# A change to a kernel

A Trainium2 kernel in raw Bass. Each change is traced through the code before it is run; then its result is given, and at the end why.

## The inputs

From the reference program:

~~~python
D_MODEL = 1024
BATCH = 1
SEQ = 1024
DEPTH = 1
D_MIX = D_MODEL
D_POOL = D_MIX // 2
POOL_WINDOWS = (2, 4, 8, 16)
N_POOL_GROUPS = len(POOL_WINDOWS)
POOL_GROUP = D_POOL // N_POOL_GROUPS
HEAD_DIM = 64
D_ATTN = D_MIX - D_POOL
N_HEADS = D_ATTN // HEAD_DIM
N_KV_HEADS = 2
GQA_GROUP = N_HEADS // N_KV_HEADS
D_KV = N_KV_HEADS * HEAD_DIM
WINDOW = 128
BLOCK = 128
IN_WIDTHS = (D_POOL, D_POOL, D_ATTN, D_KV, D_KV, D_ATTN)
D_IN = sum(IN_WIDTHS)
EPS = 1e-6
NEG_INF = -1e30
CHUNK = 64
Q_BLOCK = 128
H_FOX = 8
H_CHK = 8
W_FOX = H_FOX * HEAD_DIM
W_CHK = H_CHK * HEAD_DIM
LEFT_CHUNKS = 8
MAX_REL = 128
N_REL = 2 * MAX_REL + 1
N_BRANCH = 2
D_FF = 4 * D_MODEL
NEG = -1e30
N_IN = 3 * W_FOX + H_FOX + 3 * W_CHK + N_BRANCH * D_MODEL
SPLITS = tuple(np.cumsum([W_FOX, W_FOX, W_FOX, H_FOX, W_CHK, W_CHK, W_CHK]).tolist())
_drawn_inputs = setup_inputs
def setup_inputs(seed=0):
    out = dict(first_inputs(seed))
    for name, value in second_inputs(seed + 1).items():
        if name != "x":
            out[name + "_2"] = value
    return out
def setup_inputs(seed=0):
    import zlib
    import numpy as np
    out = dict(_drawn_inputs(seed))
    spreads = {}
    factors = {'attn_sinks': 5.432,
     'norm1_2': 8.0,
     'rel_bias_2': 3.264,
     'norm2_2': 3.597,
     'final_norm_2': 2.673}
    for name, (base, spread) in spreads.items():
        noise = np.random.default_rng([zlib.crc32(name.encode()), seed]).standard_normal(out[name].shape)
        drawn = base * np.exp(spread * noise) if base else spread * noise
        out[name] = __import__('jax').numpy.asarray(drawn.astype(out[name].dtype))
    for name, factor in factors.items():
        out[name] = (out[name] * factor).astype(out[name].dtype)
    return out
~~~

## The kernel

This version passes the check below. Parts that the changes do not touch are left out, as marked.

~~~python
import concourse.bass as bass
from concourse import mybir
from contextlib import ExitStack
F32 = mybir.dt.float32
F32R = mybir.dt.float32r
ALU = mybir.AluOpType
ACT = mybir.ActivationFunctionType
EPS = 1e-6
NEG = -1e30
BIG = 3.0e38
H = 512
ROUNDS = 4
class Shared(float):
    pass
class Step:
    __slots__ = ("shared", "stream", "value", "cost", "emit", "after", "begin", "done", "urgency", "late")
    def __init__(self, stream, value, cost, emit, after):
        self.stream, self.value, self.cost, self.emit, self.after = stream, value, cost, emit, after
        self.begin = self.done = None
        self.shared = isinstance(cost, Shared)
        self.urgency = stream.urgency
class Stream:
    def __init__(self, plan, engine, name, urgency, unit=1, slack=0):
        self.engine, self.name, self.urgency, self.unit = engine, name, urgency, unit
        self.slack = slack
        self.steps = []
        self.sem = plan.scope.enter_context(plan.nc.semaphore(name))
        plan.streams.append(self)
    def __call__(self, cost, emit, *after):
        flat, todo = [], list(after)
        while todo:
            a = todo.pop(0)
            if isinstance(a, (list, tuple)):
                todo = list(a) + todo
            elif a is not None:
                flat.append(a)
        s = Step(self, self.unit * (len(self.steps) + 1), cost, emit, flat)
        self.steps.append(s)
        return s
class Plan:
    def __init__(self, nc, scope):
        self.nc, self.scope = nc, scope
        self.streams = []
    def merge(self):
        steps = [s for st in self.streams for s in st.steps]
        for s in steps:
            s.late = s.urgency
        best = None
        for n in range(ROUNDS):
            queues = self.forward(n > 0)
            end = max(s.done for s in steps if s.stream.unit == 1)
            if best is None or end < best[0]:
                best = (end, queues)
            self.backward(queues, end)
        return best[1]
    def backward(self, queues, end):
        users = {}
        last = {}
        for e, q in queues.items():
            for i, s in enumerate(q):
                users.setdefault(s, [])
                if i + 1 < len(q) and e == "tensor":
                    users[s].append((q[i + 1], 0))
                elif s.value < s.stream.unit * len(s.stream.steps):
                    users[s].append((s.stream.steps[s.value // s.stream.unit], 0))
                for d in s.after:
                    users.setdefault(d, []).append((s, delay(d.stream.engine, e) + s.stream.slack))
        for s in sorted(users, key=lambda s: -s.begin):
            done = min([u.late - gap for u, gap in users[s]], default=end)
            s.late = done - (s.cost + 2500 if s.stream.unit == 16 else s.cost)
    def forward(self, ranked):
        queues = {e: [] for e in ("tensor", "vector", "scalar", "gpsimd", "sync")}
        free = dict.fromkeys(queues, 0.0)
        by = {e: [s for s in self.streams if s.engine == e] for e in queues}
        at = {s.name: 0 for s in self.streams}
        wire = port = 0.0
        left = sum(len(s.steps) for s in self.streams)
        for s in self.streams:
            for st in s.steps:
                st.begin = st.done = None
        while left:
            best = None
            for e, streams in by.items():
                mine = None
                for s in streams:
                    i = at[s.name]
                    if i >= len(s.steps):
                        continue
                    st = s.steps[i]
                    if any(d.done is None for d in st.after):
                        continue
                    t = free[e]
                    for d in st.after:
                        t = max(t, d.done + delay(d.stream.engine, e) + s.slack)
                    if st.shared:
                        t = max(t, port - 130)
                    rank = st.late if ranked else st.urgency
                    if mine is None or (t, rank) < mine[:2]:
                        mine = (t, rank, s.name, st, s)
                if mine and (best is None or mine[0] < best[0]):
                    best = (mine[0], e, mine[3], mine[4])
            if best is None:
                stuck = [(s.name, at[s.name], [(d.stream.name, d.value) for d in s.steps[at[s.name]].after
                                               if d.done is None])
                         for s in self.streams if at[s.name] < len(s.steps)]
                raise ValueError("no step can begin: %r" % stuck[:12])
            t, e, st, s = best
            st.begin = t
            if st.shared:
                port = t + st.cost
            if s.unit == 16:
                wire = max(wire, t + 1600) + st.cost
                st.done = wire + 900
                free[e] = t + 60
            else:
                st.done = t + st.cost
                free[e] = st.done
            at[s.name] += 1
            queues[e].append(st)
            left -= 1
        return queues
    def emit(self, engine, queue):
        seen = {}
        for st in queue:
            for d in st.after:
                if seen.get(d.stream.name, 0) < d.value:
                    engine.wait_ge(d.stream.sem, d.value)
                    seen[d.stream.name] = d.value
            st.emit(engine).then_inc(st.stream.sem, st.stream.unit)
def delay(source, sink):
    return 260 if sink == "tensor" else 200 if source == "tensor" or source == sink else 140
class Ring:
    def __init__(self, n):
        self.n, self.next, self.users = n, 0, [[] for _ in range(n)]
    def take(self):
        i = self.next % self.n
        self.next += 1
        old, self.users[i] = self.users[i], []
        return i, old
    def free(self, i, *steps):
        self.users[i] = [s for s in steps if s is not None]
def dve(n):
    return 75 + 1.04 * n
def dve2(n):
    return Shared(125 + 0.52 * n)
def act(n):
    return 95 + 0.83 * n
def dve_shared(n):
    return Shared(75 + 1.04 * n)
def act_exp(n):
    return 280 + 0.83 * n
def pool(n):
    return Shared(280 + 0.9 * n)
def pool2(n):
    return Shared(250 + 2.05 * n)
def two_block_kernel(nc, xt, w1, wo1, w2, wfa, wba, wbb, wo2, wup, wdn, poolw, vec, alibi, relb,
                     consts, out):
    G_PRE, G_POST, G_N1, G_N2, G_FIN, PSC, SINK, FB, RELC = 0, 8, 16, 24, 32, 40, 44, 52, 60
    x1d = nc.dram_tensor("x1_scratch", (2, 128, 8, H), F32, kind="Internal").ap()
    oad = nc.dram_tensor("oa_scratch", (4, 128, 1024), F32, kind="Internal").ap()
    obd = nc.dram_tensor("ob_scratch", (4, 128, 1024), F32, kind="Internal").ap()
    gd = nc.dram_tensor("gate_scratch", (16, 128, 1024), F32, kind="Internal").ap()
    cd = nc.dram_tensor("c_scratch", (64, 128), F32, kind="Internal").ap()
    x2d = nc.dram_tensor("x2_scratch", (2, 128, 8, H), F32, kind="Internal").ap()
    fd = nc.dram_tensor("f_scratch", (7, 128, 14, H), F32, kind="Internal").ap()
    fsd = nc.dram_tensor("fs_scratch", (2, 128, 4, H), F32, kind="Internal").ap()
    with ExitStack() as scope:
        P = Plan(nc, scope)
        def sb(stack, name, shape, dt=F32):
            return stack.enter_context(nc.sbuf_tensor(name, shape, dt))
        def region(*groups):
# ... lines 172 to 182 left out
            sb(scope, "hold_%d" % len(holds), [128, size // 4], F32)
            holds.append(size)
        named, holds = {}, []
        cst = sb(scope, "cst", [128, 256])
        vc = sb(scope, "vc", [128, 68])
        sm = sb(scope, "sm", [128, 96])
        region([("Hh", [128, 2, 8, H], F32R)])
        region([("Hl", [128, 2, 8, H], F32R)])
        Hh, Hl = named["Hh"], named["Hl"]
        Wh = sb(scope, "Wh", [128, 2, 1024], F32R)
        Wl = sb(scope, "Wl", [128, 2, 1024], F32R)
        Wr = sb(scope, "Wr", [128, 3, 1024])
        region([("xa", [128, 2, 8, H], F32)],
# ... lines 196 to 222 left out
        T = named
        xa, C, y, xb, xe = T["xa"], T["C"], T["y"], T["xb"], T["xe"]
        acc, hb = T["acc"], T["hb"]
        def ps(name):
            return scope.enter_context(nc.psum_tensor(name, [128, H], F32))
        S = [ps("S%d" % i) for i in range(2)]
        TB = [ps("T%d" % i) for i in range(2)]
        PV = ps("PV")
        DB = [ps("D%d" % i) for i in range(3)]
        s_ring, t_ring, d_ring, pv_ring = Ring(2), Ring(2), Ring(3), Ring(1)
        ident = cst[:, 0:128]
        ones = cst[:, 128:256]
# ... lines 235 to 237 left out
        pe_qk = Stream(P, "tensor", "pe_qk", 3, slack=400)
        pe = Stream(P, "tensor", "pe_dense", 4)
        pe_warm = Stream(P, "tensor", "pe_warm", 9)
        a_norm = Stream(P, "scalar", "act_norm", 0)
# ... lines 242 to 266 left out
        def dma(stream, dst, src, kb, *after):
            return stream(kb * 1024 / 360.0, lambda e: e.dma_start(dst, src), *after)
        def once(name, dst, src, kb, *after, urgency=1):
            return dma(Stream(P, "sync", name, urgency, 16), dst, src, kb, *after)
        raw_ring, w_ring = Ring(3), Ring(2)
        on_pool = [False]
        def split(src, dst_hi, dst_lo, waits, *loads_after, rows=1):
            r, old = raw_ring.take()
            dst = Wr[:, r, :] if rows == 1 else Wr[:, r, :].rearrange("p (n c) -> p n c", n=rows)
            ld = dma(d_w[r], dst, src, 512, old, *loads_after)
            hi = a_w(act(1024), lambda e: e.copy(dst_hi, Wr[:, r, :]), ld, waits)
            sub = g_w if on_pool[0] else v_w
            lo = sub(pool2(1024) if on_pool[0] else dve_shared(1024), lambda e: e.tensor_tensor(
                dst_lo, Wr[:, r, :], dst_hi.bitcast(F32), ALU.subtract), hi, waits)
            raw_ring.free(r, hi, lo)
            return hi, lo
        def weights(src, rows=1):
            w, old = w_ring.take()
            hi, lo = split(src, Wh[:, w, :], Wl[:, w, :], old, rows=rows)
            return w, hi, lo
        def mm_group(out_ap, terms, waits, cost):
            n = len(terms)
            last = None
            for i in range(0, n, 4):
                part = terms[i:i + 4]
                def emit(e, part=part, i=i):
                    for j, (st, mv, _) in enumerate(part):
                        m = e.matmul(out_ap, st, mv, start=(i + j == 0), stop=(i + j == n - 1))
                    return m
                need = [s for t in part for s in t[2]]
                last = pe(cost * len(part), emit, waits if i == 0 else None, need)
            return last
        def product(wslot, hi, lo, kcount, koff, mh, ml, ready, n=H):
            d, old = d_ring.take()
            wh = lambda k: Wh[:, wslot, (koff + k) * 128:(koff + k + 1) * 128]
            wl = lambda k: Wl[:, wslot, (koff + k) * 128:(koff + k + 1) * 128]
            ks = k_order if kcount == 8 else range(kcount)
            terms = [(wh(k), mh(k), ready(k)[0:1] + [hi]) for k in ks]
            terms += [(wh(k), ml(k), ready(k)) for k in ks]
            terms += [(wl(k), mh(k), [lo]) for k in ks]
            return d, mm_group(DB[d][:, 0:n], terms, old, 227 * n // H)
        k_order = list(range(8))
        h_ready = [[None] * 8 for _ in range(2)]
        h_users = [None, None]
        def proj(job, half):
            w, hi, lo = job
            d, t = product(w, hi, lo, 8, 0, lambda k: Hh[:, half, k, :], lambda k: Hl[:, half, k, :],
                           lambda k: h_ready[half][k])
            h_users[half] = t
            return d, t
        later = []
        def flush():
            while later:
                later.pop(0)[1]()
        def run_jobs(order, evac):
            for src, key, halves in order:
                job = weights(src)
                for half in halves:
                    d, t = proj(job, half)
                    w_ring.free(job[0], t)
                    for x in later:
                        x[0] -= 1
                    while later and later[0][0] <= 0:
                        later.pop(0)[1]()
                    f = evac(key, half, d, t)
                    if f:
                        later.append(list(f))
        def split_to(hi_ap, lo_ap, src, n, waits, after, pool_lo):
            hi = a_norm(act(n), lambda e: e.copy(hi_ap, src), after, waits)
            lo = (g_w if pool_lo else v_nlo)(pool2(n) if pool_lo else dve_shared(n), lambda e: e.tensor_tensor(
                lo_ap, src, hi_ap.bitcast(F32), ALU.subtract), hi, after)
            return hi, lo
        c_ld = once("dma_cst", cst[:, :], consts[:, 0:256], 128, urgency=0)
        loaded = once("dma_vec", vc[:, :], vec, 34, urgency=-1)
        nsink = v_norm(dve(8), lambda e: e.tensor_scalar(sm[:, 0:8], vc[:, SINK:SINK + 8], -1.0, None, ALU.mult), loaded)
        hsc = v_norm(dve(4), lambda e: e.tensor_scalar(sm[:, 8:12], vc[:, PSC:PSC + 4], 0.5, None, ALU.mult), loaded)
        n_warm = 30
        z = g_n(500, lambda e: e.memset(vt[:, :], 0.0))
        for i in range(n_warm):
            warm = pe_warm(430 if i < 12 else 215, lambda e: e.matmul(S[0][:, 0:128], vt[:, 0:128], vt[:, 0:128], start=True, stop=True), z)
        vt_free = [warm]
        s_ring.free(0, warm)
        mhalf = g_n(300, lambda e: e.memset(sm[:, 12:16], -0.5))
        ms_t = sb(scope, "ms_t", [128, 8])
        rs_t = sb(scope, "rs_t", [128, 8])
        acc_free = [[], []]
        hb_ring = Ring(3)
        every = slice(0, H)
        def squares(half, k, src, ready, cs=every):
            part, x, n = acc[:, half, cs], src[:, half, k, cs], cs.stop - cs.start
            if k == 0:
                s = a_sq(act(n), lambda e: e.activation(part, x, ACT.Square), ready, acc_free[half])
            else:
                i, old = hb_ring.take()
                s = a_sq(act(n), lambda e: e.activation(hb[:, i, cs], x, ACT.Square), ready, old)
                s = v_sq(dve_shared(n), lambda e: e.tensor_tensor(part, part, hb[:, i, cs], ALU.add), s, acc_free[half])
                hb_ring.free(i, s)
            acc_free[half] = [s]
        def rstd(half, cs=every, bank=PV, old=None):
            old = pv_ring.take()[1] if old is None else old
            b0, b1 = cs.start // 128, cs.stop // 128
            ms, rs = ms_t[:, half * 4 + b0:half * 4 + b1], rs_t[:, half * 4 + b0:half * 4 + b1]
            def sums(e):
                for b in range(b0, b1):
                    m = e.matmul(bank[:, b:b + 1], acc[:, half, b * 128:(b + 1) * 128], ones[:, 0:1],
                                 start=True, stop=True)
                return m
            a = pe_norm((b1 - b0) * 112 + 350, sums, acc_free[half], old, c_ld)
            b = v_norm(100, lambda e: e.tensor_scalar(ms, bank[:, b0:b1], 1.0 / 1024, EPS, ALU.mult, ALU.add), a)
            c = g_n(1050, lambda e: e.tensor_tensor(rs, ms, sm[:, 12:12 + b1 - b0], ALU.pow), b, mhalf)
            dg = acc[:, half, cs].rearrange("p (b t) -> p b t", b=b1 - b0)
            d = v_norm(dve_shared(cs.stop - cs.start), lambda e: e.tensor_tensor(
                dg, ident.unsqueeze(1).broadcast_to([128, b1 - b0, 128]),
                rs.unsqueeze(2).broadcast_to([128, b1 - b0, 128]), ALU.mult), c)
            f = pe_norm(1.68 * (cs.stop - cs.start), lambda e: e.matmul(
                bank[:, cs], ones, acc[:, half, cs], start=True, stop=True), d)
            acc_free[half] = [f]
            return f
        def to_h(half, k, src, gcol, rs, waits):
            i, old = hb_ring.take()
            a = v_norm(dve(H) + 50, lambda e: e.scalar_tensor_tensor(
                hb[:, i, :], src[:, half, k, :], vc[:, gcol + k:gcol + k + 1], PV[:, :], ALU.mult, ALU.mult),
                rs, old, norm_in, loaded)
            hi = a_norm(act(H), lambda e: e.copy(Hh[:, half, k, :], hb[:, i, :]), a, waits)
            lo = v_nlo(dve_shared(H), lambda e: e.tensor_tensor(Hl[:, half, k, :], hb[:, i, :],
                                                          Hh[:, half, k, :].bitcast(F32), ALU.subtract), hi, waits)
            hb_ring.free(i, hi, lo)
            h_ready[half][k] = [hi, lo]
            return a, lo
        norm_in = []
# ... lines 397 to 410 left out
        for half in range(2):
            v_sq.urgency = 4 * half
            for c in range(4):
                for k in (2 * c, 2 * c + 1):
                    squares(half, k, xa, xl[half][c])
                    g = vc[:, G_PRE + k:G_PRE + k + 1]
                    hi = a_x[half](act(H) + 130, lambda e, k=k, g=g, half=half: e.activation(
                        Hh[:, half, k, :], xa[:, half, k, :], ACT.Copy, scale=g), xl[half][c], loaded)
                    lo = v_x[half](dve_shared(H), lambda e, k=k, g=g, half=half: e.scalar_tensor_tensor(
                        Hl[:, half, k, :], xa[:, half, k, :], g, Hh[:, half, k, :].bitcast(F32), ALU.mult, ALU.subtract), hi)
                    h_ready[half][k] = [hi, lo]
            rs = rstd(half)
            rsb_ready[half] = a_norm(act(H), lambda e, half=half: e.copy(rsb[:, half, :], PV[:, :]), rs)
# ... lines 424 to 427 left out
        def scaled(half, d, t):
            return v_ev(dve(H), lambda e: e.tensor_tensor(DB[d][:, :], DB[d][:, :], rsb[:, half, :], ALU.mult), t,
                        rsb_ready[half])
        def cols(half):
            return slice(half * H, half * H + H)
        def q_evac(QQ, half, d, t, waits):
            cs, bank = cols(half), DB[d]
            h0 = a_ev(act(H), lambda e: e.activation(QQ(0)[0:64, cs], bank[0:64, :], ACT.Copy, scale=0.125), t, waits)
            h1 = a_ev(act(H), lambda e: e.activation(QQ(1)[64:128, cs], bank[64:128, :], ACT.Copy, scale=0.125), t)
            l0 = v_ev(dve(H), lambda e: e.scalar_tensor_tensor(
                QQ(0)[64:128, cs], bank[0:64, :], 0.125, QQ(0)[0:64, cs].bitcast(F32), ALU.mult, ALU.subtract), h1)
            l1 = v_ev(dve(H), lambda e: e.scalar_tensor_tensor(
                QQ(1)[0:64, cs], bank[64:128, :], 0.125, QQ(1)[64:128, cs].bitcast(F32), ALU.mult, ALU.subtract), h1)
            d_ring.free(d, l1)
            return [h1, l1]
        def k_evac(K, kset, half, d, t, waits):
            cs, bank = cols(half), DB[d]
            r = [slice(0, 64), slice(64, 128)]
            for h in range(2):
                hi = a_ev(act(H), lambda e, h=h: e.copy(K[r[h], h, 0, cs], bank[r[h], :]), t, waits)
            ends = [hi]
            for h in range(2):
                lo = v_ev(dve(H), lambda e, h=h: e.tensor_tensor(
                    K[r[h], h, 1, cs], bank[r[h], :], K[r[h], h, 0, cs].bitcast(F32), ALU.subtract), hi)
                ends.append(lo)
                ends.append(dma(d_k[kset][half][h], K[r[1 - h], h, :, cs].bitcast(F32), K[r[h], h, :, cs].bitcast(F32),
                                256, lo, waits))
            d_ring.free(d, lo)
            return ends
        def v_copy(d, t, scale=None):
            if scale is not None:
                a = v_ev(dve(H), lambda e: e.tensor_tensor(vt[:, :], DB[d][:, :], rsb[:, scale, :], ALU.mult), t,
                         rsb_ready[scale], vt_free[0])
            else:
                a = a_ev(act(H), lambda e: e.copy(vt[:, :], DB[d][:, :]), t, vt_free[0])
            d_ring.free(d, a)
            return a
        def v_evac(V, half, ready, waits):
            d, old = d_ring.take()
            def tr(e):
                for b in range(4):
                    m = e.transpose(DB[d][:, b * 128:b * 128 + 128], vt[:, b * 128:b * 128 + 128], ident)
                return m
# ... lines 471 to 485 left out
        def sm_row(i):
            return 32 + 16 * i
# ... lines 488 to 496 left out
            def qk(e):
                for hh in range(2):
                    o = S[si][:, hh * 256 + lo_col:hh * 256 + 256]
                    q = QQs[:, qt % 3, hh, b * 128:b * 128 + 128]
                    ks = slice(b * 128 + 128 - n, b * 128 + 128)
                    e.matmul(o, q, Ks[:, g, 0, ks], start=True, stop=False)
                    m = e.matmul(o, q, Ks[:, g, 1, ks], start=False, stop=True)
                return m
# ... lines 505 to 524 left out
        def swa_back(row):
# ... lines 526 to 531 left out
            def tr(e):
                for kb in kbs:
                    for hh in range(2):
                        m = e.transpose(TB[ti][:, kb * 256 + hh * 128:kb * 256 + hh * 128 + 128],
                                        SPs[:, pi, hh, kb * 128:kb * 128 + 128], ident)
                return m
# ... lines 538 to 544 left out
            t_ring.free(ti, lo)
            _, pvold = pv_ring.take()
            def pv(e):
                todo = [(kb, p) for kb in kbs for p in (ph, pl)]
                for i, (kb, p) in enumerate(todo):
                    m = e.matmul(PV[:, 0:256], Vs[:, g, b - 1 + kb, :], p[:, kb * 256:kb * 256 + 256],
                                 start=(i == 0), stop=(i == len(todo) - 1))
                return m
# ... lines 553 to 565 left out
        def attention1(qt):
            for b in range(8):
                swa_back(swa_front(qt, b))
        tg_ring = Ring(2)
        def silu2(d, t):
            i, old = tg_ring.take()
            a = a_ev(act(H), lambda e: e.activation(tg[:, i, :], DB[d][:, :], ACT.Tanh, scale=0.5), t, old)
            s = v_ev(dve(H), lambda e: e.scalar_tensor_tensor(tg[:, i, :], tg[:, i, :], 1.0, DB[d][:, :],
                                                              ALU.add, ALU.mult), a)
            d_ring.free(d, s)
            return i, s
        c_done = {}
        ub, t1, t2, pb, pwt, rcp = (T[n] for n in ("ub", "t1", "t2", "pb", "pwt", "rcp"))
        pool_old = {}
        pb_free = [None, None]
        def ev1(key, half, d, t):
            kind, i = key
            if kind in ("k", "q", "ag", "pg"):
                t = scaled(half, d, t)
            if kind == "k":
                st1["k"][half] = k_evac(Ks, 0, half, d, t, None)
            elif kind == "q":
                old = st1["end", i - 3] if i >= 3 else None
                st1["q"][i, half] = q_evac(lambda h: QQs[:, i % 3, h, :], half, d, t, old)
            elif kind == "v":
                c = v_copy(d, t, half)
                def later():
                    st1["v"][half] = v_evac(Vs, half, c, None)
                return 1, later
            elif kind == "ag":
                s, st = silu2(d, t)
                ct = C[:, half, 4 + i, :]
                f = v_ev(dve_shared(H), lambda e: e.scalar_tensor_tensor(ct, ct, 0.5, tg[:, s, :], ALU.mult, ALU.mult),
                         st, o_done[i, half])
                tg_ring.free(s, f)
                c_done[half, 4 + i] = f
            elif kind == "u":
                g, w = i, 2 << i
                u = ub[:, g % 2, :]
                if half == 0:
                    z = v_ev(80, lambda e: e.memset(u[:, 0:16], 0.0), attn1_end, pool_old.get((g - 2, 1)))
                else:
                    z = None
                into = u[:, 16 + half * H:16 + half * H + H]
                cp = v_ev(dve(H), lambda e: e.tensor_tensor(into, DB[d][:, :], rsb[:, half, :], ALU.mult), t,
                          attn1_end, pool_old.get((g - 2, 1)), rsb_ready[half])
                d_ring.free(d, cp)
                uu = u[:, half * H:half * H + 528]
                bufs = [t1[:, half, :], t2[:, half, :]]
                src, off, last = uu, 0, [cp, z, pool_old.get((g - 1, half))]
                for lv in range(g + 1):
                    dst, sh = bufs[lv % 2], 1 << lv
                    off2 = off + sh
                    last = v_ev(dve_shared(528 - off2), lambda e, dst=dst, src=src, off2=off2, off=off, sh=sh:
                                e.tensor_tensor(dst[:, off2:528], src[:, off2:528], src[:, off:528 - sh], ALU.add), last)
                    src, off = dst, off2
                pt = pb[:, half, :]
                waits = [last, pb_free[half], attn1_end[-1]]
                if half == 0:
                    m = v_ev(90, lambda e: e.tensor_tensor(pt[:, 0:16], src[:, 16:32], rcp[:, g, :], ALU.mult), waits, rc_ld)
                    v_ev(90, lambda e: e.tensor_tensor(pt[:, 0:16], pt[:, 0:16], uu[:, 16:32], ALU.subtract), m)
                    f = v_ev(dve_shared(496), lambda e: e.scalar_tensor_tensor(
                        pt[:, 16:H], src[:, 32:528], 1.0 / w, uu[:, 32:528], ALU.mult, ALU.subtract), last)
                else:
                    f = v_ev(dve_shared(H), lambda e: e.scalar_tensor_tensor(
                        pt, src[:, 16:528], 1.0 / w, uu[:, 16:528], ALU.mult, ALU.subtract), waits)
                pool_old[g, half] = f
                pooled[g, half] = f
            elif kind == "pg":
                g = i
                s, st = silu2(d, t)
                def later():
                    pool_mix(g, half, s, st)
                return 2, later
        def pool_mix(g, half, s, st):
                m, old = d_ring.take()
                mx = pe(858, lambda e: e.matmul(DB[m][:, :], pwt[:, g * 128:g * 128 + 128], pb[:, half, :],
                                                start=True, stop=True), pooled[g, half], old, pw)
                pb_free[half] = mx
                f = v_ev(dve(H), lambda e: e.scalar_tensor_tensor(
                    C[:, half, g, :], DB[m][:, :], sm[:, 8 + g:9 + g], tg[:, s, :], ALU.mult, ALU.mult),
                    mx, st, hsc, norm1_end)
                d_ring.free(m, f)
                tg_ring.free(s, f)
                c_done[half, g] = f
        pooled = {}
        attn1_end = []
        J = lambda lst: [(w1[n], key, halves) for n, key, halves in lst]
        both = [0, 1]
        first = [(12, ("k", 0), [0]), (8, ("q", 0), [0]), (13, ("v", 0), [0]), (9, ("q", 1), [0]),
                 (12, ("k", 0), [1]), (8, ("q", 0), [1]), (13, ("v", 0), [1]), (9, ("q", 1), [1])]
        a_w.urgency = v_w.urgency = 1
        run_jobs(J(first[:3]), ev1)
        a_w.urgency = v_w.urgency = 5
        for i in range(3):
            d_w[i].urgency = 2
        on_pool[0] = True
        run_jobs(J(first[3:]), ev1)
        flush()
        attention1(0)
        attention1(1)
        run_jobs(J([(10, ("q", 2), both)]), ev1)
        attention1(2)
        run_jobs(J([(11, ("q", 3), both)]), ev1)
        attention1(3)
        run_jobs(J([(14 + i, ("ag", i), both) for i in range(3)]), ev1)
        attn1_end[:] = st1["end", 3] + st1["end", 2]
        pw = once("dma_poolw", pwt[:, :], poolw, 256, attn1_end)
        rc_ld = once("dma_counts", rcp[:, :, :], consts[:, 256:320], 32, attn1_end)
        on_pool[0] = False
        pool_jobs = []
        for g in range(4):
            pool_jobs += [(g, ("u", g), both), (4 + g, ("pg", g), both)]
        run_jobs(J(pool_jobs + [(17, ("ag", 3), both)]), ev1)
        flush()
        pool_end = [c_done[1, 3]]
        xb_ld = {}
        for half in range(2):
            for c in range(4):
                xb_ld[half, c] = dma(d_x[half * 4 + c], xb[:, half, 2 * c:2 * c + 2, :],
                                     xt[half, :, 2 * c:2 * c + 2, :], 512, attn1_end, xb_ld.get((half, c - 1)))
        k_order[:] = [4, 5, 6, 0, 1, 2, 3, 7]
        for half in range(2):
            old = h_users[half]
            for i, k in enumerate(k_order):
                h_ready[half][k] = list(split_to(Hh[:, half, k, :], Hl[:, half, k, :], C[:, half, k, :], H,
                                                 old, c_done[half, k], i % 3 == 1))
        y_ready = {}
        def ev2(n, half, d, t):
            cp = a_ev(act(H), lambda e: e.copy(y[:, half, n, :], DB[d][:, :]), t, h_ready[half][n], h_ready[half][7], h_ready[half][k_order[4]])
            d_ring.free(d, cp)
            y_ready[half, n] = cp
            squares(half, n, y, [cp] + attn1_end)
        def residual_and_norm(half):
            rs = rstd(half)
            xs = []
            for k in range(8):
# ... lines 703 to 705 left out
                b = v_res(dve_shared(H), lambda e, yk=yk, xk=xk: e.tensor_tensor(xk, xk, yk, ALU.add), a, xb_ld[half, k // 2])
                xs.append(b)
            pv_ring.free(0, a)
            sp = dma(d_s[half], x1d[half], xb[:, half, :, :], 2048, xs[-1])
# ... lines 710 to 712 left out
            for k in range(8):
                a, lo = to_h(half, k, xb, G_N1, rs, h_users[half])
            pv_ring.free(0, a)
            return sp, [b, a, lo, h_ready[half][7][0]], xs[-1]
        for half in range(2):
            on_pool[0] = False
            run_jobs([(wo1[n], n, [half]) for n in range(8)], ev2)
            if half == 0:
                x1_spill0, _, y0_end = residual_and_norm(0)
# ... lines 722 to 729 left out
        def forget_weights():
            r, rold = raw_ring.take()
            w, wold = w_ring.take()
            ld = dma(d_w[r], Wr[:, r, 0:64], wfa, 32, rold)
            src = Wr[:, r, 0:64].rearrange("p (k c) -> p k c", k=8)
            dst = Wh[:, w, 0:128].rearrange("p (k c) -> p k c", k=8)
            hi = a_w(act(64), lambda e: e.copy(dst[:, :, 0:8], src), ld, wold)
            lo = v_w(dve(64), lambda e: e.tensor_tensor(dst[:, :, 8:16], src, dst[:, :, 0:8].bitcast(F32),
                                                        ALU.subtract), hi)
            raw_ring.free(r, hi, lo)
            return w, dst, lo
        def forget_proj(job, half):
            w, Wf, ready = job
            d, old = d_ring.take()
            terms = [(Wf[:, k, :], Hh[:, half, k, :], h_ready[half][k][0:1] + [ready]) for k in range(8)]
            terms += [(Wf[:, k, :], Hl[:, half, k, :], h_ready[half][k]) for k in range(8)]
            t = mm_group(DB[d][0:16, :], terms, old, 227)
            w_ring.free(w, t)
            h_users[half] = t
            c = a_ev(act(H), lambda e: e.copy(fT[:, half * H:half * H + H], DB[d][0:16, :]), t)
            d_ring.free(d, c)
            f_parts[half] = c
        def forget_cumulate():
            _, old = pv_ring.take()
            def tr(e):
                for b in range(8):
                    m = e.transpose(PV[:, b * 16:b * 16 + 16], fT[:, b * 128:b * 128 + 128], cst[0:16, 0:16])
                return m
# ... lines 758 to 774 left out
            def cum(e):
                e.matmul(PV[:, 0:64], triu[:, :], L2, start=True, stop=True)
                return e.matmul(PV[:, 64:128], ones, L2, start=True, stop=True)
# ... lines 778 to 844 left out
                def qk(e, si=si, a0=a0, a1=a1):
                    q = sl["QQ"][:, hh, qb * 128:qb * 128 + 128]
                    o = S[si][:, 0:a1 - a0]
                    e.matmul(o, q, sl["K"][:, hh, 0, k0 * 128 + a0:k0 * 128 + a1], start=True, stop=False)
                    return e.matmul(o, q, sl["K"][:, hh, 1, k0 * 128 + a0:k0 * 128 + a1], start=False, stop=True)
# ... lines 850 to 891 left out
                def tr(e, lay=lay, ti=ti):
                    for kb, qs, o in lay:
                        for i, q in enumerate(qs):
                            r = rows[q]
                            c0 = (kb - r["k0"]) * 128
                            m = e.transpose(TB[ti][:, o + i * 128:o + i * 128 + 128],
                                            SP[:, r["pi"], c0:c0 + 128], ident)
                    return m
# ... lines 900 to 905 left out
                def pv(e, lay=lay, ph=ph, pl=pl, done=done):
                    i = done
                    for kb, qs, o in lay:
                        for p in (ph, pl):
                            m = e.matmul(PV[:, qs[0] * 128:qs[-1] * 128 + 128], sl["V"][:, hh, kb, :],
                                         p[:, o:o + 128 * len(qs)], start=(i == 0), stop=(i == n_mm - 1))
                            i += 1
                    return m
# ... lines 914 to 930 left out
        def attention2(pair):
            for hd in (2 * pair, 2 * pair + 1):
                bias = head_bias(hd)
                for j in range(4):
                    pair_back(hd, j, [row_front(hd, 2 * j, bias), row_front(hd, 2 * j + 1, bias)])
        def ev3(key, half, d, t):
            kind, pr = key
            sl = slot[pr % 2]
# ... lines 939 to 950 left out
                def later():
                    st2["v", pr, half] = v_evac(sl["V"], half, c, old)
                return 1, later
        def w2jobs(pr, halves, kinds="qkv"):
            base = 0 if pr < 4 else 12
            return [(w2[base + {"q": 0, "k": 4, "v": 8}[kd] + pr % 4], (kd, pr), halves) for kd in kinds]
# ... lines 957 to 968 left out
        def gate_place(i):
            return ma if i < 8 else gbv
# ... lines 971 to 1001 left out
        def load_o(which, src, waits):
            for i in range(4):
                o_ready[which, i] = split(src[i], oh[:, i, :], ol[:, i, :], waits, list(o_spill[which, i].values()))
        def branch(job, n2, half, which):
            w, hi, lo = job
            cs = cols(half)
            return product(w, hi, lo, 4, n2 * 4, lambda k: oh[:, k, cs], lambda k: ol[:, k, cs],
                           lambda k: list(o_ready[which, k]))
# ... lines 1010 to 1056 left out
        def ev4(n, half, d, t):
            xk = xe[:, half, n, :]
            f = v_ev(dve(H), lambda e: e.tensor_tensor(xk, DB[d][:, :], xk, ALU.add), t, x2_ld[half, n // 2])
            d_ring.free(d, f)
            squares(half, n, xe, [f] + branch_end)
# ... lines 1062 to 1064 left out
        def ev4s(n, half, d, t):
            ev4(n, half, d, t)
            i = n % 4
            x2_sp[half, n] = x2_prev[i] = dma(d_x2[i], x2d[half, :, n, :], xe[:, half, n, :], 256,
                                              v_ev.steps[-1], x2_prev[i])
        raw_ready = {}
        def norm_h(half, gcol, order):
            rs = rstd(half)
            for k in order:
                xk = xe[:, half, k, :]
                a = v_norm(dve(H) + 50, lambda e, xk=xk, k=k: e.scalar_tensor_tensor(
                    xk, xk, vc[:, gcol + k:gcol + k + 1], PV[:, :], ALU.mult, ALU.mult), rs, x2_sp[half, k], loaded)
                hi = a_norm(act(H), lambda e, xk=xk, k=k: e.copy(Hh[:, half, k, :], xk), a, h_users[half])
                lo = v_nlo(dve_shared(H), lambda e, xk=xk, k=k: e.tensor_tensor(
                    Hl[:, half, k, :], xk, Hh[:, half, k, :].bitcast(F32), ALU.subtract), hi, h_users[half])
                h_ready[half][k] = [hi, lo]
                raw_ready[half, k] = a
            pv_ring.free(0, a)
# ... lines 1083 to 1098 left out
        def ev_up(f, half, d, t):
            i, old = r_ring.take()
            r = tg[:, i, :]
            a = a_ev(act(H), lambda e: e.activation(r, DB[d][:, :], ACT.Relu), t, old, branch_end)
            v = v_ev(dve(H), lambda e: e.scalar_tensor_tensor(r, DB[d][:, :], 0.0, r, ALU.max, ALU.mult), a)
            d_ring.free(d, v)
            fs_spill[half, f] = dma(d_fs[i], fsd[half, :, f, :], r, 256, v, old)
            r_ring.free(i, fs_spill[half, f])
        run_jobs([(wup[f], f, [0]) for f in range(4)], ev_up)
# ... lines 1108 to 1116 left out
            def less(e, out, a, b):
                return e.tensor_tensor(out, a, b, ALU.subtract)
# ... lines 1119 to 1129 left out
        run_jobs([(wup[f], f, [1]) for f in range(4)], ev_up)
# ... lines 1131 to 1134 left out
        sx_users = [[s for u in hb_ring.users for s in u] for _ in range(4)]
        def wslot(buf, i, kn):
            return buf[:, i // 2, (i % 2) * H:(i % 2) * H + kn * 128].rearrange("p (j f) -> p j f", j=kn)
        def operand(src, kn, *ready):
            i, old = wq.take()
            wh, wl = wslot(Wh, i, kn), wslot(Wl, i, kn)
            hi = a_w(act(128 * kn), lambda e: e.copy(wh, src), ready, old)
            lo = v_w(dve_shared(128 * kn), lambda e: e.tensor_tensor(wl, src, wh.bitcast(F32), ALU.subtract), hi, old)
            return i, hi, lo
# ... lines 1144 to 1150 left out
        def raw_buf(r):
            return Wr[:, r, :] if r < 3 else gap
        def raw_job(src, n):
            r, old = raw4.take()
            return r, dma(d_w4[r], raw_buf(r)[:, 0:n], src, n // 2, old)
# ... lines 1156 to 1184 left out
        def group(classes, evac):
# ... lines 1186 to 1196 left out
            for p, bk in all_order if len(source) == 7 else one_class_order:
# ... lines 1198 to 1212 left out
                for i in range(0, len(terms), 4):
                    part = terms[i:i + 4]
                    def emit(e, part=part, i=i, n=len(terms), bank=bank, first=first):
                        for j, (st, mv, _) in enumerate(part):
                            m = e.matmul(bank[:, :], st, mv, start=first and i + j == 0, stop=i + j == n - 1,
                                         skip_group_check=not first)
                        return m
# ... lines 1220 to 1229 left out
        def up_cut(r):
            halves = raw_buf(r).rearrange("p (i j f) -> p i j f", i=2, j=4)
            return halves[:, 0], halves[:, 1]
# ... lines 1233 to 1242 left out
            def square(i, after):
                return v_ev(dve_shared(H), lambda e: e.scalar_tensor_tensor(one(i), one(i), 0.0, one(i), ALU.max, ALU.mult), after)
# ... lines 1245 to 1274 left out
                def diff(o, a, b, *after):
                    return g_t(pool2(H), lambda e: e.tensor_tensor(one(o), one(a), one(b), ALU.subtract), after)
# ... lines 1277 to 1319 left out
        def to_whole_jobs():
            for i in range(2):
                w_ring.users[i] = wq.users[2 * i] + wq.users[2 * i + 1]
            for i in range(3):
                raw_ring.users[i] = raw4.users[i]
            w_ring.next, raw_ring.next = wq.next // 2 % 2, raw4.next % 4 % 3
        def to_half_jobs():
            for i in range(4):
                wq.users[i] = list(w_ring.users[i // 2])
            for i in range(3):
                raw4.users[i] = raw_ring.users[i]
            wq.next, raw4.next = w_ring.next % 2 * 2, raw_ring.next % 3
# ... lines 1332 to 1353 left out
        def reload(half, c, after):
            ld = dma(d_x[half * 4 + c], xe[:, half, 2 * c:2 * c + 2, :], x2d[half, :, 2 * c:2 * c + 2, :], 512,
                     stage_old[half], [x2_sp[half, n] for n in range(8)], after)
            x_add[half, 2 * c] = x_add[half, 2 * c + 1] = ld
# ... lines 1358 to 1362 left out
        d_ring = Ring(3)
# ... lines 1364 to 1379 left out
            def add(half, n, b, t):
                xk = xe[:, half, n, :]
                x_add[half, n] = v_ev(dve(H), lambda e: e.tensor_tensor(xk, b, xk, ALU.add), t, x_add[half, n])
                return x_add[half, n]
            def add_p1(half, n):
                xk = xe[:, half, n, :]
                x_add[half, n] = g_t(pool2(H), lambda e: e.tensor_tensor(xk, xk, p1t, ALU.add), s["p1"], x_add[half, n])
                return x_add[half, n]
# ... lines 1388 to 1410 left out
        def down_cut(kn):
            def cut(r):
                tiles = raw_buf(r)[:, 0:256 * kn].rearrange("p (j i f) -> p i j f", i=2, f=128)
                return tiles[:, 0], tiles[:, 1]
            return cut
# ... lines 1416 to 1418 left out
        now = {5: {}, 1: {}}
        def next_chunk(which, at):
            c, kn, p0 = chunks[at]
            sent = [s for g in range(p0, p0 + kn) for s in f_spill[g]]
            for i, p in enumerate(classes[which]):
                late = std_done[min(5 + i, 7)] if at == 0 and which == 1 else None
                name = fill(fd[p - 1, :, p0:p0 + kn, :], kn, [sent, late])
                if p in now[which]:
                    unused.append(now[which][p])
                now[which][p] = name
# ... lines 1429 to 1455 left out
        d_ring = Ring(5)
        for i in range(5):
            d_ring.users[i] = bank_old[i // 3][i % 3]
        d_ring.next = 3 if group_n[0] % 2 == 1 else 0
# ... lines 1460 to 1463 left out
        def final(half, cs=every, bank=PV, old=None):
            acc_free[half] = sums_done[cs.start]
            rs = rstd(half, cs, bank, old)
            for k in range(8):
                xk = xe[:, half, k, cs]
                a = v_fin(dve(cs.stop - cs.start), lambda e, xk=xk, k=k: e.scalar_tensor_tensor(
                    xk, xk, vc[:, G_FIN + k:G_FIN + k + 1], bank[:, cs], ALU.mult, ALU.mult), rs)
                if k % 2 == 1:
                    s = d_out[len(stores) % len(d_out)]
                    stores.append(dma(s, out[half, :, k - 1:k + 1, cs], xe[:, half, k - 1:k + 1, cs],
                                      (cs.stop - cs.start), a, stores[-len(d_out):][:1] if len(stores) >= len(d_out) else None))
            return a
# ... lines 1476 to 1489 left out
            def _(e):
                P.emit(e, queues["tensor"])
            @block.vector
            def _(e):
                P.emit(e, queues["vector"])
            @block.scalar
            def _(e):
                P.emit(e, queues["scalar"])
            @block.gpsimd
            def _(e):
                P.emit(e, queues["gpsimd"])
            @block.sync
            def _(e):
                P.emit(e, queues["sync"])
                for s in written:
                    e.wait_ge(s.stream.sem, s.value)
def kernel(**inputs):
    import numpy as np
    import concourse.bacc as bacc
    from concourse.bass_utils import run_bass_kernel_spmd
    arrays = layouts({k: np.asarray(v) for k, v in inputs.items()})
    nc = bacc.Bacc("TRN2", target_bir_lowering=False, num_devices=1)
    aps = [nc.dram_tensor(n, a.shape, F32, kind="ExternalInput").ap() for n, a in arrays.items()]
    out = nc.dram_tensor("out", (2, 128, 8, H), F32, kind="ExternalOutput").ap()
    two_block_kernel(nc, *aps, out)
    r = run_bass_kernel_spmd(nc, [arrays], core_ids=[0])
    o = r.results[0]["out"]
    return np.ascontiguousarray(o.transpose(0, 3, 2, 1).reshape(1, 1024, 1024))
def layouts(i):
    import numpy as np
    def jobs(w, k=8):
        n = w.shape[1] // 128
        return w.reshape(k, 128, n, 128).transpose(2, 1, 0, 3).reshape(n, 128, k * 128)
    def branch(w):
        return w.reshape(4, 128, 4, 2, 128).transpose(2, 1, 3, 0, 4).reshape(4, 128, 1024)
    def columns(v):
        return v.reshape(8, 128).T
    def rows(v):
        return np.broadcast_to(v[None, :], (128, v.shape[0]))
# ... lines 1529 to 1541 left out
        w1=jobs(i["w_in"][0]),
# ... lines 1543 to 1561 left out
~~~

## The check

Each version is built for the chip and then run in the instruction-level simulator with its race detector on. The run must end, and the outputs must be finite and agree with the reference within bounds. A version can fail by a data race, a semaphore race, a deadlock, NaN or inf, wrong values, a read of memory that it has not written, or a refusal by the build. The simulator fills memory that was never written with NaN and refuses most reads of bytes that still belong to an earlier tile.

## Change 1, to the kernel above

~~~diff
--- before.py
+++ after.py
@@ -111,7 +111,7 @@
             if s.unit == 16:
                 wire = max(wire, t + 1600) + st.cost
                 st.done = wire + 900
-                free[e] = t + 60
+                free[e] = t + 430
             else:
                 st.done = t + st.cost
                 free[e] = st.done
@@ -340,7 +340,7 @@
         loaded = once("dma_vec", vc[:, :], vec, 34, urgency=-1)
         nsink = v_norm(dve(8), lambda e: e.tensor_scalar(sm[:, 0:8], vc[:, SINK:SINK + 8], -1.0, None, ALU.mult), loaded)
         hsc = v_norm(dve(4), lambda e: e.tensor_scalar(sm[:, 8:12], vc[:, PSC:PSC + 4], 0.5, None, ALU.mult), loaded)
-        n_warm = 30
+        n_warm = 16
         z = g_n(500, lambda e: e.memset(vt[:, :], 0.0))
         for i in range(n_warm):
             warm = pe_warm(430 if i < 12 else 215, lambda e: e.matmul(S[0][:, 0:128], vt[:, 0:128], vt[:, 0:128], start=True, stop=True), z)
@@ -651,11 +651,33 @@
         pooled = {}
         attn1_end = []
         J = lambda lst: [(w1[n], key, halves) for n, key, halves in lst]
+        def twin(*sources):
+            open_, keys = [], (("k", 0), ("q", 0))
+            for src in sources:
+                w, hi, lo = weights(src)
+                d, old = d_ring.take()
+                open_.append((w, hi, lo, d, old))
+            for k in range(0, 8, 2):
+                for w, hi, lo, d, old in open_:
+                    at = lambda buf, k: buf[:, w, k * 128:k * 128 + 128]
+                    for n, (W, X, wr) in enumerate(((Wh, Hh, hi), (Wh, Hl, hi), (Wl, Hh, lo))):
+                        def emit(e, k=k, n=n, W=W, X=X, at=at, d=d):
+                            for j in (k, k + 1):
+                                m = e.matmul(DB[d][:, :], at(W, j), X[:, 0, j, :], start=(j + n == 0),
+                                             stop=(j == 7 and n == 2))
+                            return m
+                        ready = [h_ready[0][j][n == 1] for j in (k, k + 1)]
+                        t = pe(454, emit, ready, wr, old)
+            for (w, hi, lo, d, old), key in zip(open_, keys):
+                w_ring.free(w, t)
+                h_users[0] = t
+                ev1(key, 0, d, t)
         both = [0, 1]
         first = [(12, ("k", 0), [0]), (8, ("q", 0), [0]), (13, ("v", 0), [0]), (9, ("q", 1), [0]),
                  (12, ("k", 0), [1]), (8, ("q", 0), [1]), (13, ("v", 0), [1]), (9, ("q", 1), [1])]
         a_w.urgency = v_w.urgency = 1
-        run_jobs(J(first[:3]), ev1)
+        twin(w1[12], w1[8])
+        run_jobs(J(first[2:3]), ev1)
         a_w.urgency = v_w.urgency = 5
         for i in range(3):
             d_w[i].urgency = 2
~~~

### Trace

1. The hunks in the diff's order.
   - `forward`: a planned DMA now holds its queue for 430 instead of 60. Only the model's times and the resulting queue orders change.
   - `n_warm` goes from 30 to 16: fewer warm matmuls into `S[0][:, 0:128]`.
   - New `twin`: takes two `w_ring` slots and two `d_ring` banks, and adds `pe` steps of two matmuls each over `Wh`, `Wl`, `Hh` and `Hl`, with per-step waits.
   - Call site: `twin(w1[12], w1[8])` replaces the first two entries of `first[:3]`; `run_jobs(J(first[2:3]), ev1)` keeps the third.

2. Hunk 1. Can a changed model time break an order? `emit` places waits from `st.after` and walks the merged queue; `free[e]` appears in no wait value. A stream's steps still go out in stream order through `at[s.name]`, so semaphore values stay monotone per stream. The merge could only raise "no step can begin" for a cyclic dependence, which times do not create. This closes.

3. Hunk 2. With 16 trips, `warm` is the sixteenth `pe_warm` step. `vt_free = [warm]` and `s_ring.free(0, warm)` both name the last one, and TensorE completes matmuls in program order, as the Trainium skill's TensorE page states. This closes.

4. `twin`, slots. At the start `w_ring = Ring(2)` and `raw_ring = Ring(3)` are unused. The first trip, `weights(w1[12])`, gives w = 0, raw slot 0, hi0 and lo0. The second, `weights(w1[8])`, gives w = 1, raw slot 1, hi1 and lo1. `d_ring = Ring(3)` gives d = 0, then d = 1. Nothing is taken twice, and `v` afterwards takes w = 0, raw slot 2 and d = 2.

5. `twin`, accumulation. For each bank, k runs over 0, 2, 4, 6 and n over 0, 1, 2, so 12 steps and 24 matmuls. `start=(j + n == 0)` holds only at j = 0, n = 0, the bank's first matmul. `stop=(j == 7 and n == 2)` holds only at the last. The two open groups lie in different tensors `DB[0]` and `DB[1]`, each [128, 512] fp32, one 2 KiB bank. By the Trainium skill's PSUM page a start clears bits in its own bank only, so interleaving them is sound.

6. `twin`, H operands. `ready = [h_ready[0][j][n == 1] for j in (k, k + 1)]` picks index 0 (hi) for n = 0 and 2, where `X` is `Hh`, and index 1 (lo) for n = 1, where `X` is `Hl`. `X` and `W` are bound as defaults in `emit`, as are `k`, `n`, `at` and `d`. These operands match their waits.

7. `twin`, weight operand. Is the slot bound the same way? `at = lambda buf, k: buf[:, w, k * 128:k * 128 + 128]` has parameters `buf` and `k` only. `w` is free in it, a variable of `twin` itself. Passing `at=at` freezes which lambda is called, but not the `w` that lambda looks up.

8. When is it called? `pe(454, emit, ...)` only stores `emit` in a `Step`; it is called by `st.emit(engine)` in `P.emit`, inside the block, long after `twin` has returned. The last assignment to `w` in `twin` is the final loop `for (w, hi, lo, d, old), key in zip(open_, keys)`, whose second trip sets w = 1. Every one of the 24 steps therefore reads `Wh[:, 1, ...]` or `Wl[:, 1, ...]`.

9. First trips with that value.
   - Step 1 (meant for k weights, d = 0, n = 0): writes `DB[0]` from `Wh[:, 1, 0:256]`. It waits on hi0 (`a_w` value 1) and the hi parts of H chunks 0 and 1. The writer of `Wh[:, 1]` is hi1, `a_w` value 2, which is not among the waits.
   - Step 2 (n = 1): same slot, waits hi0 and the two `Hl` steps.
   - Step 3 (n = 2): reads `Wl[:, 1, 0:256]`, waits lo0 (`v_w` value 1); the writer is lo1, value 2.
   - Step 4 (open 1, d = 1): the first that waits on hi1. Step 6 is the first that waits on lo1.

10. Could another wait order hi1 and lo1 before steps 1 to 3? Only engine order could: hi1 before the `a_x` copies of chunks 0 and 1 on ScalarE, and lo1 before the `v_x` subtractions of those chunks (or before lo0, which precedes it in its own stream) on VectorE. lo1 needs a second 512 KB load, then hi1 (about 945 ns in the model), then its own 1140 ns. In the plan, lo1 is due at step 6, three 454 ns steps after step 3 wants lo0, so the ranking favours placing H chunk 0's work first. The `d_w`, `d_x`, `a_x` and `v_x` declarations are left out, so the exact order cannot be fixed; no printed wait imposes it.

11. Middle trip, k = 4, n = 0, open 0: reads `Wh[:, 1, 512:768]`. Step 6 has by then waited on lo1, so this access is ordered, but the weights are still those of `w1[8]`. Last trip, k = 6, n = 2, open 1: slot 1 is intended and correct.

12. Values apart from order: `DB[0]` receives the q product instead of the k product. `ev1(("k", 0), 0, 0, t)` scales it and `k_evac` writes it to `Ks` for half 0. The attention of the first half then uses q as keys, finite but wrong if slot 1 happened to be ready.

13. Remaining places. `w_ring.free(w, t)` runs with the right slots, and `t` is the last `pe` step, so later refills wait on all reads. `ev1` for `q` and `k` returns nothing to be deferred. `run_jobs(J(first[2:3]), ev1)` queues the `v` callback as before.

14. Weighing. Wrong keys are certain on every schedule. Earlier in the run, steps 1 to 3 read slot 1 of `Wh` and `Wl` with no wait on hi1 or lo1. That unordered read against the ScalarE and VectorE writes is likely to be met first by the race detector. If the merge happened to place hi1 and lo1 ahead of the first H copies, the failure would be wrong values instead. The forecast is a data race on the weight slot.

Verdict before the run: it fails with a data race (chance of passing: 2 in 100).

### Result

The version read memory that it had not written, or went out of bounds.

~~~text
RuntimeError: Attempt to read data for sbuf tensor Wh (id: 13) accessed memory that's uninitialized
~~~

## Trying a fix

Steps 7 to 10 found this fault. The message names `Wh`: the early `DB[0]` steps look up the final `w` = 1 and wait only on hi0, so slot 1 is read before hi1 writes it. The repair must bind `w` in `at` per pair, for `Wl` too.

~~~diff
--- before.py
+++ after.py
@@ -660,5 +660,5 @@
             for k in range(0, 8, 2):
                 for w, hi, lo, d, old in open_:
-                    at = lambda buf, k: buf[:, w, k * 128:k * 128 + 128]
+                    at = lambda buf, k, w=w: buf[:, w, k * 128:k * 128 + 128]
                     for n, (W, X, wr) in enumerate(((Wh, Hh, hi), (Wh, Hl, hi), (Wl, Hh, lo))):
                         def emit(e, k=k, n=n, W=W, X=X, at=at, d=d):
~~~

Bound at definition, `w` gives `DB[0]` slot 0 and `DB[1]` slot 1, matching hi0, lo0, hi1 and lo1 on every step, so both the unwritten read and the wrong product close. The patch adds no step, wait or memory. What remains is a second fault hidden by the early stop: the 430 queue time and the two open groups reorder the plan, and an order that only the old plan supplied could now be missing. All printed waits look complete, so a pass is likely. Chance of passing: 88 in 100.

The patched version passed the check.

The run confirms that binding `w` cures the fault in the simulator; the patched version was not run on a chip. It adds no wait and gives up nothing of the change. "wait only on hi0" is false: those steps also wait on H chunks, and the third waits on lo0. "must bind `w` in `at`" is too strong: a `w=w` default in `emit`, passed on, would serve. No run tested the 430 or the 16 warm matmuls alone.

## Why change 1 failed

A Python closure looks up a free variable when it is called, and a default argument is taken when the function is made; the rule is Python's, applied to the printed code. Before the change, `product` protected these reads: its `wh` and `wl` use `wslot`, a parameter that each call binds afresh, and it calls them at once, while it builds `terms`, so the stored steps hold finished operands.

A chip would be harmed too, by the code alone: the first bank never gets the k product, and at best gets the q product, so wrong keys follow on any timing (not run).

The trace in hindsight. Steps 7 to 9 found the cause, and step 12 its effect on the values. Step 14 went wrong in naming the failure: "That unordered read against the ScalarE and VectorE writes is likely to be met first by the race detector". It assumed that a race report would precede the memory check.

Step 9 had the facts for the other answer. This is the opening use of slot 1: step 4 of the trace found both rings unused, so no earlier tile had filled `Wh[:, 1]`. A read placed before hi1 thus meets bytes never written, which the check section names as a failure in its own right. Step 10 even held that the plan favours H chunk 0's work before lo1, which points to the read coming early; for `Wh` the same question should have been asked of hi1, with the second 512 KB load ahead of it. On a reused slot, stale data and a race would have been the natural forecast instead.

To carry over. When emit callbacks are stored and run later, check every free name inside nested functions, lambdas included, for a rebinding before the call, not only the defaults of the outer function. If the misdirected read falls on a buffer's first use and the plan places it before its first write, expect an uninitialized read rather than a race report.
